# Reordering the last pair's down projection so that its combine shares start earlier, with the evacuation of both halves on the scalar engine

A Trainium2 kernel in raw Bass, reviewed for correctness before it was run.

## The reference

~~~python
import math
import jax, jax.numpy as jnp
from jax import lax
import numpy as np
D_MODEL = 1024
BATCH = 1
SEQ = 256
DEPTH = 1
DEC_BATCH = 8
DEC_SEQ = 4
PAST_LEN = 2048
PAGE_SIZE = 128
D_PLE = 256
MIX_A = D_MODEL // 2
MIX_B = D_MODEL - MIX_A
H_A = 4
DV_A = MIX_A // H_A
DK_A = DV_A // 2
H_B = 4
DV_B = MIX_B // H_B
DK_B = DV_B
N_EXPERTS = 32
TOP_K = 4
D_FF = D_MODEL
SWIGLU_LIMIT = 7.0
SWIGLU_ALPHA = 1.702
CHUNK = 64
EXPERT_BLOCK = 128
LN_EPS = 1e-5
NORM_EPS = 1e-6
LB_FLOOR = 1e-20
DEEPNORM_ALPHA = (2 * DEPTH) ** 0.25
DEEPNORM_BETA = (8 * DEPTH) ** -0.25
SPLIT_SIZES = (H_A * DK_A, H_A * DK_A, MIX_A, MIX_A, H_A, H_A, H_B * DK_B, H_B * DK_B, MIX_B, MIX_B)
N_IN = sum(SPLIT_SIZES)
SPLIT_POINTS = tuple(int(s) for s in np.cumsum(SPLIT_SIZES)[:-1])
kernel_name = 'mlstm_hgrn2_moe_deepnorm_step'
def _layernorm(x, g, b):
    xf = x.astype(jnp.float32)
    mu = jnp.mean(xf, axis=-1, keepdims=True)
    var = jnp.mean(jnp.square(xf - mu), axis=-1, keepdims=True)
    y = (xf - mu) * lax.rsqrt(var + LN_EPS) * g.astype(jnp.float32) + b.astype(jnp.float32)
    return y.astype(x.dtype)
def _head_rmsnorm(h, g):
    H, Dv = h.shape[-2:]
    h = h * lax.rsqrt(jnp.mean(jnp.square(h), axis=-1, keepdims=True) + NORM_EPS)
    return h * g.astype(jnp.float32).reshape(H, Dv)
def _chunk_len(T):
    return CHUNK if T % CHUNK == 0 else T
def _to_chunks(a, L):
    B, T = a.shape[:2]
    return jnp.swapaxes(a.reshape((B, T // L, L) + a.shape[2:]), 0, 1)
def _from_chunks(a):
    nc, B, L = a.shape[:3]
    return jnp.swapaxes(a, 0, 1).reshape((B, nc * L) + a.shape[3:])
def _masked_exp(log_v, mask):
    return jnp.where(mask, jnp.exp(jnp.where(mask, log_v, 0.0)), 0.0)
def _mlstm_scan(q, k, v, i_log, f_log, C0, n0, m0):
    T = q.shape[1]
    L = _chunk_len(T)
    causal = jnp.tril(jnp.ones((L, L), dtype=bool))[None, :, :, None]
    def step(carry, xs):
        C, n, m = carry
        qc, kc, vc, ic, fc = xs
        b = jnp.cumsum(fc, axis=1)
        m_t = jnp.maximum(b + m[:, None], b + lax.cummax(ic - b, axis=1))
        inter = jnp.exp(b + m[:, None] - m_t)
        log_d = b[:, :, None] - b[:, None, :] + ic[:, None, :] - m_t[:, :, None]
        d = _masked_exp(log_d, causal)
        s = jnp.einsum('bthd,bshd->btsh', qc, kc) * d
        num = jnp.einsum('btsh,bshv->bthv', s, vc) + inter[..., None] * jnp.einsum('bthd,bhdv->bthv', qc, C)
        den = jnp.sum(s, axis=2) + inter * jnp.einsum('bthd,bhd->bth', qc, n)
        h = num / jnp.maximum(jnp.abs(den), jnp.exp(-m_t))[..., None]
        m_new = m_t[:, -1]
        w = jnp.exp(b[:, -1:] - b + ic - m_new[:, None])
        decay = jnp.exp(b[:, -1] + m - m_new)
        C = decay[..., None, None] * C + jnp.einsum('bsh,bshd,bshv->bhdv', w, kc, vc)
        n = decay[..., None] * n + jnp.einsum('bsh,bshd->bhd', w, kc)
        return (C, n, m_new), h
    xs = tuple(_to_chunks(a, L) for a in (q, k, v, i_log, f_log))
    (C, n, m), h = lax.scan(step, (C0, n0, m0), xs)
    return _from_chunks(h), C, n, m
def _hgrn2_scan(q, k, v, f_log, S0):
    T = q.shape[1]
    L = _chunk_len(T)
    causal = jnp.tril(jnp.ones((L, L), dtype=bool))[None, :, :, None, None]
    def step(S, xs):
        qc, kc, vc, fc = xs
        g = jnp.cumsum(fc, axis=1)
        dec = _masked_exp(g[:, :, None] - g[:, None, :], causal)
        a = jnp.sum(qc[:, :, None] * kc[:, None] * dec, axis=-1)
        o = jnp.einsum('btsh,bshv->bthv', a, vc) + jnp.einsum('bthd,bhdv->bthv', qc * jnp.exp(g), S)
        g_last = g[:, -1]
        S = jnp.exp(g_last)[..., None] * S + jnp.einsum('bshd,bshv->bhdv', kc * jnp.exp(g_last[:, None] - g), vc)
        return S, o
    xs = tuple(_to_chunks(a, L) for a in (q, k, v, f_log))
    S, o = lax.scan(step, S0, xs)
    return _from_chunks(o), S
def _mixer(x, C0, n0, m0, S0, w_in_l, ig_bias_l, fg_bias_l, norm_a_l, lb_l, norm_b_l, w_out_l):
    B, T, _ = x.shape
    f32 = jnp.float32
    proj = jnp.einsum('btd,dn->btn', x, w_in_l).astype(f32)
    qa, ka, va, oa, ia, fa, qb, fb, ib, gb = jnp.split(proj, SPLIT_POINTS, axis=-1)
    qa = qa.reshape(B, T, H_A, DK_A)
    ka = ka.reshape(B, T, H_A, DK_A) * (DK_A ** -0.5)
    va = va.reshape(B, T, H_A, DV_A)
    i_log = ia + ig_bias_l.astype(f32)
    f_log = jax.nn.log_sigmoid(fa + fg_bias_l.astype(f32))
    h_a, C, n, m = _mlstm_scan(qa, ka, va, i_log, f_log, C0.astype(f32), n0.astype(f32), m0.astype(f32))
    h_a = jax.nn.sigmoid(oa) * _head_rmsnorm(h_a, norm_a_l).reshape(B, T, MIX_A)
    lb = lb_l.reshape(H_B, DK_B)
    zf = fb.reshape(B, T, H_B, DK_B)
    f_log_b = jnp.logaddexp(jnp.log(jnp.maximum(lb, LB_FLOOR)), jnp.log1p(-lb) + jax.nn.log_sigmoid(zf))
    k_b = (1.0 - lb) * jax.nn.sigmoid(-zf)
    q_b = jax.nn.silu(qb).reshape(B, T, H_B, DK_B)
    v_b = ib.reshape(B, T, H_B, DV_B)
    o_b, S = _hgrn2_scan(q_b, k_b, v_b, f_log_b, S0.astype(f32))
    h_b = jax.nn.silu(gb) * _head_rmsnorm(o_b, norm_b_l).reshape(B, T, MIX_B)
    h = jnp.concatenate([h_a, h_b], axis=-1).astype(x.dtype)
    return h @ w_out_l, C, n, m, S
def _moe(x, w_router_l, b_router_l, wg, bg, wu, bu, wd, bd):
    B, T, D = x.shape
    n_tok = B * T
    xt = x.reshape(n_tok, D)
    logits = (xt @ w_router_l + b_router_l).astype(jnp.float32)
    top_v, top_i = lax.top_k(logits, TOP_K)
    gates = jax.nn.softmax(top_v, axis=-1)
    n_assign = n_tok * TOP_K
    e_flat = top_i.reshape(-1)
    order = jnp.argsort(e_flat)
    e_sorted = e_flat[order]
    tok_sorted = (order // TOP_K).astype(jnp.int32)
    gate_sorted = gates.reshape(-1)[order]
    counts = jnp.bincount(e_flat, length=N_EXPERTS)
    padded = (counts + EXPERT_BLOCK - 1) // EXPERT_BLOCK * EXPERT_BLOCK
    start = jnp.cumsum(counts) - counts
    pend = jnp.cumsum(padded)
    pstart = pend - padded
    dest = pstart[e_sorted] + jnp.arange(n_assign) - start[e_sorted]
    n_rows = -(-n_assign // EXPERT_BLOCK) * EXPERT_BLOCK + N_EXPERTS * EXPERT_BLOCK
    n_blocks = n_rows // EXPERT_BLOCK
    row_tok = jnp.zeros((n_rows,), jnp.int32).at[dest].set(tok_sorted)
    row_gate = jnp.zeros((n_rows,), jnp.float32).at[dest].set(gate_sorted)
    block_e = jnp.clip(jnp.searchsorted(pend, jnp.arange(n_blocks) * EXPERT_BLOCK, side='right'), 0, N_EXPERTS - 1)
    xin = xt[row_tok].reshape(n_blocks, EXPERT_BLOCK, D)
    def expert_block(args):
        xb, e = args
        gate = xb @ wg[e] + bg[e]
        up = xb @ wu[e] + bu[e]
        gate = jnp.minimum(gate, SWIGLU_LIMIT)
        up = jnp.clip(up, -SWIGLU_LIMIT, SWIGLU_LIMIT)
        glu = gate * jax.nn.sigmoid(gate * SWIGLU_ALPHA)
        return ((up + 1.0) * glu) @ wd[e] + bd[e]
    y_rows = lax.map(expert_block, (xin, block_e)).reshape(n_rows, D)
    y = jax.ops.segment_sum(y_rows.astype(jnp.float32) * row_gate[:, None], row_tok, num_segments=n_tok)
    return y.reshape(B, T, D).astype(x.dtype)
def setup_inputs(seed: int = 0) -> dict:
    key = jax.random.key(seed)
    ks = jax.random.split(key, 32)
    f32 = jnp.float32
    def nrm(k, shape, scale=1.0):
        return scale * jax.random.normal(k, shape, f32)
    return {
        'x_prompt': nrm(ks[0], (BATCH, SEQ, D_MODEL)),
        'x_sample': nrm(ks[1], (DEC_BATCH, DEC_SEQ, D_MODEL)),
        'state_mlstm_C': nrm(ks[2], (DEPTH, DEC_BATCH, H_A, DK_A, DV_A), 0.5),
        'state_mlstm_n': nrm(ks[3], (DEPTH, DEC_BATCH, H_A, DK_A), 0.5),
        'state_mlstm_m': nrm(ks[4], (DEPTH, DEC_BATCH, H_A)),
        'state_hgrn_S': nrm(ks[5], (DEPTH, DEC_BATCH, H_B, DK_B, DV_B), 0.5),
        'p_prompt': nrm(ks[6], (DEPTH, BATCH, SEQ, D_PLE)),
        'p_sample': nrm(ks[7], (DEPTH, DEC_BATCH, DEC_SEQ, D_PLE)),
        'ln_in_g': 1.0 + nrm(ks[8], (D_MODEL,), 0.02),
        'ln_in_b': nrm(ks[9], (D_MODEL,), 0.02),
        'w_in': nrm(ks[10], (DEPTH, D_MODEL, N_IN), D_MODEL ** -0.5),
        'mlstm_ig_bias': nrm(ks[11], (DEPTH, H_A), 0.1),
        'mlstm_fg_bias': jnp.linspace(3.0, 6.0, H_A, dtype=f32)[None, :] + nrm(ks[12], (DEPTH, H_A), 0.1),
        'mlstm_norm_g': 1.0 + nrm(ks[13], (DEPTH, MIX_A), 0.02),
        'hgrn_lb_logits': nrm(ks[14], (DEPTH, H_B * DK_B), 0.1),
        'hgrn_norm_g': 1.0 + nrm(ks[15], (DEPTH, MIX_B), 0.02),
        'w_out': nrm(ks[16], (DEPTH, D_MODEL, D_MODEL), DEEPNORM_BETA * D_MODEL ** -0.5),
        'ln1_g': 1.0 + nrm(ks[17], (DEPTH, D_MODEL), 0.02),
        'ln1_b': nrm(ks[18], (DEPTH, D_MODEL), 0.02),
        'w_router': nrm(ks[19], (DEPTH, D_MODEL, N_EXPERTS), D_MODEL ** -0.5),
        'b_router': nrm(ks[20], (DEPTH, N_EXPERTS), 0.01),
        'w_gate': nrm(ks[21], (DEPTH, N_EXPERTS, D_MODEL, D_FF), D_MODEL ** -0.5),
        'b_gate': nrm(ks[22], (DEPTH, N_EXPERTS, D_FF), 0.01),
        'w_up': nrm(ks[23], (DEPTH, N_EXPERTS, D_MODEL, D_FF), D_MODEL ** -0.5),
        'b_up': nrm(ks[24], (DEPTH, N_EXPERTS, D_FF), 0.01),
        'w_down': nrm(ks[25], (DEPTH, N_EXPERTS, D_FF, D_MODEL), DEEPNORM_BETA * D_FF ** -0.5),
        'b_down': nrm(ks[26], (DEPTH, N_EXPERTS, D_MODEL), 0.01),
        'w_ple_gate': nrm(ks[27], (DEPTH, D_MODEL, D_MODEL), D_MODEL ** -0.5),
        'w_ple_proj': nrm(ks[28], (DEPTH, D_PLE, D_MODEL), D_PLE ** -0.5),
        'ln2_g': 1.0 + nrm(ks[29], (DEPTH, D_MODEL), 0.02),
        'ln2_b': nrm(ks[30], (DEPTH, D_MODEL), 0.02),
    }
def reference(x_prompt, x_sample, state_mlstm_C, state_mlstm_n, state_mlstm_m, state_hgrn_S,
              p_prompt, p_sample, ln_in_g, ln_in_b, w_in, mlstm_ig_bias, mlstm_fg_bias,
              mlstm_norm_g, hgrn_lb_logits, hgrn_norm_g, w_out, ln1_g, ln1_b,
              w_router, b_router, w_gate, b_gate, w_up, b_up, w_down, b_down,
              w_ple_gate, w_ple_proj, ln2_g, ln2_b):
    f32 = jnp.float32
    lb_soft = jax.nn.softmax(hgrn_lb_logits.astype(f32), axis=0)
    lower_bounds = jnp.cumsum(lb_soft, axis=0) - lb_soft[0]
    def trunk(x, p, C_in, n_in, m_in, S_in):
        x = _layernorm(x, ln_in_g, ln_in_b)
        Cs, ns, ms, Ss = [], [], [], []
        for l in range(DEPTH):
            mix, C, n, m, S = _mixer(x, C_in[l], n_in[l], m_in[l], S_in[l], w_in[l], mlstm_ig_bias[l],
                                     mlstm_fg_bias[l], mlstm_norm_g[l], lower_bounds[l],
                                     hgrn_norm_g[l], w_out[l])
            x = _layernorm(DEEPNORM_ALPHA * x + mix, ln1_g[l], ln1_b[l])
            ple = jax.nn.sigmoid(x @ w_ple_gate[l]) * (p[l] @ w_ple_proj[l])
            ffn = _moe(x, w_router[l], b_router[l], w_gate[l], b_gate[l], w_up[l], b_up[l],
                       w_down[l], b_down[l])
            x = _layernorm(DEEPNORM_ALPHA * x + ffn + ple, ln2_g[l], ln2_b[l])
            Cs.append(C)
            ns.append(n)
            ms.append(m)
            Ss.append(S)
        return x, jnp.stack(Cs), jnp.stack(ns), jnp.stack(ms), jnp.stack(Ss)
    bp = x_prompt.shape[0]
    C_zero = jnp.zeros((DEPTH, bp, H_A, DK_A, DV_A), f32)
    n_zero = jnp.zeros((DEPTH, bp, H_A, DK_A), f32)
    m_zero = jnp.zeros((DEPTH, bp, H_A), f32)
    S_zero = jnp.zeros((DEPTH, bp, H_B, DK_B, DV_B), f32)
    y_prompt, C_p, n_p, m_p, S_p = trunk(x_prompt, p_prompt, C_zero, n_zero, m_zero, S_zero)
    y_sample, C_s, n_s, m_s, S_s = trunk(x_sample, p_sample, state_mlstm_C, state_mlstm_n,
                                         state_mlstm_m, state_hgrn_S)
    return (y_prompt, y_sample, C_p, n_p, m_p, S_p, C_s, n_s, m_s, S_s)
_drawn_inputs = setup_inputs
def setup_inputs(seed=0):
    import zlib
    import numpy as np
    out = dict(_drawn_inputs(seed))
    spreads = {}
    factors = {'mlstm_norm_g': 22.323,
     'hgrn_norm_g': 6.559,
     'b_router': 3.272,
     'b_gate': 24.919,
     'b_up': 36.112,
     'b_down': 8.0,
     'ln2_g': 8.433,
     'ln2_b': 8.03}
    for name, (base, spread) in spreads.items():
        noise = np.random.default_rng([zlib.crc32(name.encode()), seed]).standard_normal(out[name].shape)
        drawn = base * np.exp(spread * noise) if base else spread * noise
        out[name] = __import__('jax').numpy.asarray(drawn.astype(out[name].dtype))
    for name, factor in factors.items():
        out[name] = (out[name] * factor).astype(out[name].dtype)
    return out
~~~

## The kernel before

This version passed the check below.

Parts that the change does not touch are left out, as marked.

~~~python
from contextlib import ExitStack
import numpy as np
import concourse.bass as bass
from concourse import mybir
F32 = mybir.dt.float32
BF16 = mybir.dt.bfloat16
I32 = mybir.dt.int32
U32 = mybir.dt.uint32
U8 = mybir.dt.uint8
ALU = mybir.AluOpType
ACT = mybir.ActivationFunctionType
AX_X = mybir.AxisListType.X
P = 128
D = 1024
KT = D // P
NP, NSEQ, TS = 256, 8, 4
NS = NSEQ * TS
QW = D // 4
NT = NP + NS
TILES = [(0, P), (P, P), (NP, NS)]
H = 4
DKA, DV = 64, 128
NE, TOPK = 32, 4
DPLE = 256
BLK = 64
NPAIR = NE // 2
NXP = (NT * TOPK - 1) // BLK // 2 + 1
NEXTRA = 2 * NXP
NBLK = NE + NEXTRA
CHUNKS = [BLK * c for c in range(1, -(-NT // BLK))]
ALPHA = 2.0 ** 0.25
LN_EPS, NORM_EPS, LB_FLOOR = 1e-5, 1e-6, 1e-20
PLE_PAIR0, PLE_LAST = 5, 14
BIAS_PAIR = 3
UNITS = [(0, (0,)), (0, (1,)), (1, (0,)), (1, (1,)), (2, (0, 1))]
ROUTE_BANKS = (7, 2, 0)
ROW_BANKS, KEY_BANKS = (7, 2), (5, 6)
V_BANKS = ((6, 7, 5), (2, 3, 2))
RANK_BANK, STAT_BANK = 4, 3
FIRST_BANKS = (6, 4, 2)
LAST_UNITS, LAST_BANKS = (0, 2, 1, 3, 4), (6, 7, 4, 5, 0)
CB_BANKS = (6, 7, 6, 7, 6)
GATHERS = NPAIR - 2
LIMIT, SWIGLU_ALPHA = 7.0, 1.702
LEVELS = [1, 2, 4, 8, 16, 32, 64]
RING = 12
W_GROUPS = [2056, 1544, 0, 512, 2568, 1024, 3080]
IF_TILE, VW = 8, 129
V_B = 4 * VW
IF_COL = 1536
IN_SLOTS = 4 * len(W_GROUPS)
OUT_SLOT0 = IN_SLOTS
PRE = OUT_SLOT0 + KT
NPLACE, UNITS_PER = 6, 12
MIXED = (0, 2)
LAST = NPAIR - 1
STAGES = [(p, w) for p in range(NPAIR - 2) for w in range(3)] + \
         [(LAST - 1, 0), (LAST - 1, 1), (LAST, 0), (LAST, 1), (LAST - 1, 2), (LAST, 2)]
CF_IDENT, CF_SAME, CF_QUARTER, CF_FIRST = 0, 128, 256, 260
CF_ONES, CF_TRI, CF_HEAD, CF_PMOD, CF_IOTA, CF_SEQ, CF_TRI4 = 260, 388, 516, 1028, 1156, 1220, 1228
CF_SEQH = 1356
CF_W = 1388
GW_AT = 960
C_UNITS = [(0, 0), (0, 1), (1, 0), (1, 1)]
S_UNITS = [(0, 0), (1, 0), (2, 0), (3, 0), (0, 1), (1, 1), (2, 1), (3, 1)]
STATE_BANKS = (6, 7, 2)
# ... lines 67 to 99 left out
def trunk_step(nc, a, o):
# ... lines 101 to 112 left out
    with ExitStack() as ctx:
# ... lines 114 to 128 left out
        class Semaphores(dict):
            def __missing__(self, name):
                self[name] = ctx.enter_context(nc.semaphore(name))
                return self[name]
        S = Semaphores()
# ... lines 134 to 150 left out
        G = sb("G", [P, H, NT])
        KB, QB = sb("KB", [P, H, NT]), sb("QB", [P, H, NT])
        GB, OA = sb("GB", [P, H, NT]), sb("OA", [P, H, NT])
        QK = sb("QK", [P, 4, NT])
        T = [sb("T0", [P, H, NT])]
        EM = sb("EM", [P, H, NT])
        T += [sb(f"T{n}", [P, H, NT]) for n in (1, 2, 3)]
        V = sb("V", [P, 2, V_B + H * DV])
# ... lines 159 to 213 left out
        UA, UB = view(EM, 0, 9 * DV), view(T[1], 0, 9 * DV)
        HA, HB = T[2], T[3]
        VBA, VBB = over("VBA", [P, NSEQ * DV], "rows", 0, "rows")[:, :], view(QB, 0, NSEQ * DV)
# ... lines 217 to 238 left out
        GT = over("GT", [P, NT], "AA", 4608, "AA")
        OT = [over("OT0", [P, NT], "AA", 2496, "AA", BF16), over("OT1", [P, NT], "masks", 0, "masks", BF16),
# ... lines 241 to 243 left out
        OH = over("OH", [P, 3, 4 * BLK], "AA", 3072, "AA", BF16)
        GW = over("GW", [P, 3, 2 * BLK], "AA", GW_AT, "AA")
# ... lines 246 to 249 left out
        ps = ctx.enter_context(nc.psum_tensor("ps", [P, 8, 512], F32))
        def fill_of(stage, part, q):
            return 4 * stage + 2 * part + q - sum(stage >= n for n in (0, 2))
        def place_at(g):
            return (ring[:, 0:4, :], four[1], ring[:, 4:8, :], ring[:, 8:12, :], four[0], four[2])[g % NPLACE]
        def fill_sem(g):
            return (slot_full[0], four_full[1], slot_full[4], slot_full[8], four_full[0], four_full[2])[g % NPLACE]
        def fill_full(g):
            earlier = (3, 0, 3, 3, 0, 0)[g % NPLACE] + (g % NPLACE == 0) + (g % NPLACE == 1 and g >= 7)
            return 16 * (earlier + g // NPLACE + 1)
        def weights(stage, k, q):
            if stage in MIXED and k < 4:
                here = (k < 2) == (stage == 0)
# ... lines 263 to 319 left out
        NLV = 2 + len(LEVELS)
        LVL_TILE = {10: 0, 11: 1, 13: 2, 14: 3, 15: 4, 16: 5, 17: 6, 18: 7, 19: 8}
        NPROJ = 29
# ... lines 323 to 554 left out
        def _(pe):
# ... lines 556 to 752 left out
            def transpose_mixed(u, banks, done):
                for i in range(2):
# ... lines 755 to 757 left out
                    last.then_inc(done, 1)
                nc.tensor.transpose(ps[:, banks[2], 0:P], u[:, 8 * DV:9 * DV], ident).then_inc(done, 1)
            tiles = [(g, j) for g in range(2) for j in range(4)] + [(None, 0)] + \
                    [(g, j) for g in range(2, 7) for j in range(4)]
# ... lines 762 to 816 left out
            def project_out(i, half_way=None):
                t0, r = TILES[i]
                for k in range(KT):
# ... lines 820 to 841 left out
                    if i == 2 and k < KT - 1:
                        last.then_inc(S["slots_used"], 1)
                if i == 2:
                    pe.wait_ge(S["out_mm"], 6)
# ... lines 846 to 892 left out
            def sample_ranks():
                pe.wait_ge(S["pick_ok"], 3)
                rank(2, 2, cf[:, CF_TRI4:CF_TRI4 + P], pick[0:NS, 2, :], NE)
                mm(ps[:, RANK_BANK, P + 3 * NE:P + 4 * NE], ones[0:NS, :], pick[0:NS, 2, :],
                   start=False, stop=True).then_inc(S["rank_mm"], 1)
            def sample_rows():
                pe.wait_ge(S["partq_ok"], 3)
# ... lines 900 to 924 left out
            def ple_product(n, u):
                i, halves = UNITS[u]
                t0, r = TILES[i]
                if u == 0:
                    pe.wait_ge(S["xr_ok"], min(n + 1, KT))
                    for m in (n,) if n < KT else (n, n + 1):
                        pe.wait_ge(S[f"ple_w_in{m % 2}"], 16 * (m // 2 + 1))
                    pe.wait_ge(S["cb_added"], 5 * (PLE_PAIR0 + n if n < KT else PLE_LAST))
                if u >= 2:
                    pe.wait_ge(S["ple_added"], 5 * n + u - 1)
                units = [v for half in halves for v in columns(i, half, 6 + u % 2)]
                if n < KT:
# ... lines 937 to 943 left out
            def normed_again(k):
                pe.wait_ge(*((S["xTe_ok"], 4 + 4 * PLE_PAIR0) if k == 0 else (S["ple_added"], 5 * k - 1)))
                cols_k = slice(k * P, (k + 1) * P)
                for i in range(2):
# ... lines 948 to 950 left out
            def all_gates():
                pe.wait_ge(S["cb_added"], 5 * BIAS_PAIR)
                for i, (t0, r) in enumerate(TILES):
                    last = nc.tensor.transpose(ps[0:NE, 6, t0:t0 + r], gate_of[0:r, i, 0:NE], ident[0:r, 0:r])
# ... lines 955 to 967 left out
            def beside_down(p, k):
# ... lines 969 to 972 left out
                if PLE_PAIR0 <= p < PLE_PAIR0 + KT and 1 <= k <= 5:
                    if k == 1:
                        pe.wait_ge(S["xTe_ok"], 4 + 4 * min(p + 1, GATHERS))
                    ple_product(p - PLE_PAIR0, k - 1)
            def gather(k0, nk, bank, c0, w):
                for k in range(k0, k0 + nk):
                    out, cols_k = ps[:, bank, (k - k0) * w:(k - k0 + 1) * w], slice(k * P, (k + 1) * P)
# ... lines 980 to 983 left out
                last.then_inc(S["rows_mm"], 1)
            def gates_to_rows(bank):
                for i, (t0, r) in enumerate(TILES):
                    last = nc.tensor.transpose(ps[:, bank, t0:t0 + r], GW[0:r, i, :], ident[0:r, 0:r])
                last.then_inc(S["gt_mm"], 1)
            def last_h(k):
                if k == 3:
                    for half in range(2):
                        h_transposes(LAST, half, half)
            def combine_split(n, ot):
                i, halves = (n // 2, (n % 2,)) if n < 4 else (2, (0, 1))
                t0, r = TILES[i]
                for q in range(3):
                    for half in halves:
                        for out, c in columns(i, half, CB_BANKS[n]):
                            last = mm(out, ot[:, t0:t0 + r], z[q][:, c], start=q == 0, stop=q == 2)
                last.then_inc(S["cb_mm"], 1)
            def combine_unit(n, gt, bank=None):
                bank = CB_BANKS[n] if bank is None else bank
                i, halves = (n // 2, (n % 2,)) if n < 4 else (2, (0, 1))
                t0, r = TILES[i]
                for half in halves:
                    for out, c in columns(i, half, bank):
                        last = mm(out, gt[:, t0:t0 + r], y_s[:, c], start=True, stop=True)
                last.then_inc(S["cb_mm"], 1)
            def products(p, bank0, lhs, w, sel_p, after_k, done, halves_last=False):
                for half in range(2 if w < 2 else 0):
                    mm(ps[:, bank0 + half, :], sel_p[:, :, :].rearrange("p q s -> p (q s)"),
                       bias3[:, w, half * 512:(half + 1) * 512], start=True, stop=False)
                stage = STAGES.index((p, w)) if isinstance(p, int) else len(STAGES) + w
                def one_half(k, half):
                    for q in range(2):
                        last = mm(ps[64 * q:64 * q + 64, bank0 + half, :], lhs(k, q),
                                  weights(stage, k, q)[:, half * 512:(half + 1) * 512],
                                  start=w == 2 and k == 0, stop=k == KT - 1)
                        if k == KT - 1:
                            last.then_inc(done, 1)
                        elif half == 1 and (k == 3 or stage in MIXED and k == 1):
                            last.then_inc(S["slots_used"], 1)
                for k in range(KT):
                    if stage in MIXED and k < 4:
                        if k == (0 if stage == 0 else 2):
                            g = 0 if stage == 0 else 7
                            pe.wait_ge(fill_sem(g), fill_full(g))
                        elif k % 2 == 0:
                            for q in range(2):
                                pe.wait_ge(two_full[q], 16 * (1 + MIXED.index(stage)))
                    elif stage == len(STAGES) - 1 and k == 6:
                        for q in range(2):
                            pe.wait_ge(slot_full[1 + q], 64)
                    elif k % 4 == 0:
                        for g in (fill_of(stage, k // 4, q) for q in range(2)):
                            if isinstance(p, int):
                                pe.wait_ge(fill_sem(g), fill_full(g))
                            else:
                                pe.wait_ge(fill_sem(g), (p - NPAIR) * 32 + fill_full(g))
                    for half in range(2):
                        if halves_last and k == KT - 2 and half == 1:
                            continue
                        if halves_last and k == KT - 1 and half == 1:
                            one_half(k - 1, 1)
                        one_half(k, half)
                    after_k(k)
            def x_cols(g, c0):
                return lambda k, q: rows_x(g, k)[:, c0 + 64 * q:c0 + 64 * q + 64]
            def h_transposes(p, half, bank):
                pe.wait_ge(S["h_ok"], p * 2 + 2)
                for j in range(4):
                    c = (4 * half + j) * P
                    last = nc.tensor.transpose(ps[:, bank, j * P:(j + 1) * P], y_s[:, c:c + P], ident)
                last.then_inc(S["ht_mm"], 1)
            def nothing(k):
                pass
            def beside_gate(p, k):
                if p == 0:
                    if k in (1, 3):
                        if k == 1:
                            pe.wait_ge(S["OH_ok"], 1)
                            pe.wait_ge(S["st_ok"], 2)
                        gather(2 * (k - 1), 4, 4 + k // 2, 128, 128)
                    if k == 3:
                        pe.wait_ge(S["xTe_ok"], 2)
# ... lines 1066 to 1075 left out
                elif 2 <= k <= 6:
                    n = k - 2
                    if n == 0:
                        pe.wait_ge(S["z_by_dve"], 2 * p)
                        pe.wait_ge(S["OT_ok"], p)
                    if n < 2:
# ... lines 1082 to 1086 left out
                        if p > PLE_PAIR0:
                            pe.wait_ge(S["ple_added"], 5 * (min(p - PLE_PAIR0, KT) + (p > PLE_LAST)))
                        if p == 1:
                            pe.wait_ge(S["GT_ok"], 2)
                            pe.wait_ge(S["OT_ok"], 2)
                    else:
                        pe.wait_ge(S["cb_added"], 5 * (p - 1) + n - 1)
                    combine_split(n, OT[(p - 1) % 3])
            def later_rows(p, n):
                g = p // 2 + 1
                pe.wait_ge(S["OH_ok"], g + 1)
                if n < 2:
                    pe.wait_ge(S["cb_added"], 5 * p)
                    if p == 0:
                        pe.wait_ge(S["GT_ok"], 2)
# ... lines 1102 to 1121 left out
            for p in range(NPAIR):
# ... lines 1123 to 1128 left out
                products(p, 0, lhs, 0, sel[p % 2], lambda k: beside_gate(p, k), S["gate_mm"])
                pe.wait_ge(S["GT_ok"], min(p, GATHERS) + 2)
                if p:
                    pe.wait_ge(S["OT_ok"], min(p + 2, LAST))
                if p == 0:
                    pe.wait_ge(S["n_ok"], 1)
                products(p, 2, lhs, 1, sel[p % 2], lambda k: beside_up(p, k), S["up_mm"])
                if p >= LAST - 1:
                    continue
                for half in range(2):
                    h_transposes(p, half, half)
                if p < GATHERS:
                    pe.wait_ge(S["GW_ok"], p + 3)
                    gates_to_rows(2)
                if p >= 1:
                    pe.wait_ge(S["z_by_dve"], 2 * p)
                if p == 0:
                    pe.wait_ge(S["xTe_ok"], 4)
                pe.wait_ge(S["hTe_ok"], 2 * p + 2)
                products(p, 4, lambda k, q: hTe[:, k, 64 * q:64 * q + 64], 2, sel[p % 2],
                         lambda k: beside_down(p, k), S["y_mm"])
            def beside_last_down(k):
                if 2 <= k <= 6:
                    if k == 2:
                        pe.wait_ge(S["ple_added"], 5 * (KT + 1))
                        pe.wait_ge(S["z_by_dve"], 2 * LAST)
                    else:
                        pe.wait_ge(S["cb_added"], 5 * (LAST - 1) + max(k - 3, 0))
                    combine_split(k - 2, OT[(LAST - 1) % 3])
            pe.wait_ge(S["hTe_ok"], 2 * LAST)
            products(LAST - 1, 4, lambda k, q: hTe[:, k, 64 * q:64 * q + 64], 2, sel[(LAST - 1) % 2],
                     lambda k: last_h(k), S["y_mm"])
            pe.wait_ge(S["hTe_ok"], 2 * LAST + 2)
            products(LAST, 2, lambda k, q: hTe_last[:, k, 64 * q:64 * q + 64], 2, sel[LAST % 2],
                     beside_last_down, S["y_mm"], True)
            pe.wait_ge(S["cb_added"], 5 * LAST)
            pe.wait_ge(S["y_ok"], 1)
            for n, bank in zip(LAST_UNITS, LAST_BANKS):
                if n == 1:
                    pe.wait_ge(S["y_half"], 1)
                combine_unit(n, GT, bank)
            row_stats(3)
            with pe.If(extra > 0):
                with pe.Fori(0, NXP) as j:
                    with pe.If(extra > j):
                        p = j + NPAIR
                        pe.wait_ge(S["cb_added"], j * 5 + 5 * NPAIR)
                        pe.wait_ge(S["OH_ok"], j + (NPAIR // 2 + 1))
                        for n in range(2):
                            gather(4 * n, 4, 5 + n, 0, 128)
                        pe.wait_ge(S["GW_ok"], j + (NPAIR + 1))
                        gates_to_rows(7)
                        pe.wait_ge(S["xTe_ok"], j * 2 + (4 * GATHERS + 6))
                        pe.wait_ge(S["sel_ok"], j + (NPAIR + 1))
                        products(p, 0, x_cols(0, 0), 0, sel[0], nothing, S["gate_mm"])
                        products(p, 2, x_cols(0, 0), 1, sel[0], nothing, S["up_mm"])
                        for half in range(2):
                            h_transposes(p, half, half)
                        pe.wait_ge(S["hTe_ok"], j * 2 + (2 * NPAIR + 2))
                        products(p, 4, lambda k, q: hTe[:, k, 64 * q:64 * q + 64], 2, sel[0], nothing, S["y_mm"])
                        pe.wait_ge(S["GT_ok"], j + (NPAIR + 1))
                        pe.wait_ge(S["y_ok"], j + 2)
                        for n in range(5):
                            if n >= 2:
                                pe.wait_ge(S["cb_added"], j * 5 + (5 * NPAIR + n - 1))
                            combine_unit(n, GT)
                row_stats(4)
        @block.scalar
        def _(act):
            step = Steps(act, S["act_steps"])
            def f(out, in_, func, **kw):
                return nc.scalar.activation(out, in_, func, **kw)
            def norm_scale(i, n):
                act.wait_ge(S["ln_var"], n)
                f(mv[:, i, 2:3], mv[:, i, 1:2], ACT.Sqrt, bias=eps[:, 0:1]).then_inc(S["ln_std"], 1)
            def copy_quarters(g, b):
                for n, v in enumerate((g, b)):
                    for q in range(4):
                        rows_q = slice(q * NS, (q + 1) * NS)
                        last = f(ln_q[rows_q, n, :], v[rows_q, q * QW:(q + 1) * QW], ACT.Copy)
                last.then_inc(S["ln_q_ok"], 1)
            def copy_xT(i, first, bank0):
                t0, r = TILES[i]
                for q in range(2):
# ... lines 1213 to 1216 left out
                    else:
                        dst, src = xT4[:, q:KT:2, :, :], src.unsqueeze(2).to_broadcast([P, 4, 4, NS])
                    f(dst, src, ACT.Copy).then_inc(S["xT_ok"], 1)
            act.wait_ge(S["setup"], 1)
            f(sums[:, 0:1], eps[:, 0:1], ACT.Sqrt)
# ... lines 1222 to 1252 left out
            for c, (buf, j) in enumerate(dest):
                act.wait_ge(S["proj_mm"], c + 1)
                if buf is None:
                    for row, lo in ((0, 0), (2, 64), (3, 96)):
                        step(f(rows[:, row, :], ps[lo:lo + H, c % 2, 0:NT], ACT.Copy))
                    f(rows[:, 1, :], ps[32:32 + H, c % 2, 0:NT], ACT.Copy).then_inc(S["proj_ok"], 1)
                elif buf is GB:
                    f(buf[:, j, :], ps[:, c % 2, 0:NT], ACT.Sigmoid).then_inc(S["gb_sig"], 1)
                elif buf is OA:
                    f(buf[:, j, :], ps[:, c % 2, 0:NT], ACT.Sigmoid).then_inc(S["proj_ok"], 1)
                else:
                    f(buf[:, j, :], ps[:, c % 2, 0:NT], ACT.Copy,
                      scale=DKA ** -0.5 if buf is QK and j >= 2 else 1.0).then_inc(S["proj_ok"], 1)
                if c == 1:
                    act.wait_ge(S["ln1_in"], 32)
# ... lines 1268 to 1277 left out
                if c == 7:
                    act.wait_ge(S["proj_ok"], 8)
                    f(T[2][:, :, :], QB[:, :, :], ACT.Sigmoid).then_inc(S["gates_by_act"], 1)
                    act.wait_ge(S["pt_mm"], 1)
                    f(pT[:, :, :], ps[:, 6:8, 0:NT], ACT.Copy).then_inc(S["pT_ok"], 1)
                    act.wait_ge(S["gates_by_dve"], 3)
                    f(G[:, :, :], G[:, :, :], ACT.Ln).then_inc(S["gates_by_act"], 1)
# ... lines 1285 to 1312 left out
                if c == 22:
                    act.wait_ge(S["qk_mm"], 2)
                    f(KBq[:, :], ps[:, 3, 0:DV], ACT.Copy).then_inc(S["v_ok"], 1)
                    f(KAq[:, :], ps[:, 3, DV:DV + DKA], ACT.Copy, scale=colsq[:, 1:2]).then_inc(S["v_ok"], 1)
                    act.wait_ge(S["numA_mm"], 1)
                    for n in range(8):
# ... lines 1319 to 1335 left out
            def part(i, q):
# ... lines 1337 to 1340 left out
                if i < 2:
                    f(xb[:, i, q, :], rests[:, i, :] if q else x1[:, i, :], ACT.Copy).then_inc(S["part_ok"], 1)
                else:
                    f(xbq[:, q, :], rest_q[:, :] if q else x1q[:, :], ACT.Copy).then_inc(S["partq_ok"], 1)
            def copy_sample_rows():
                for n in range(2):
                    act.wait_ge(S["row_mm"], n + 1)
                    f(xb_s[:, :].rearrange("r (k p) -> r k p", k=KT)[:, :, 64 * n:64 * n + 64],
                      by_step(ps[0:3 * NS, ROW_BANKS[n], :]), ACT.Copy).then_inc(S["part_ok"], 1)
            for h in range(H):
                f(T[0][:, h, 0:NP], G[:, h, 0:NP], ACT.Exp, scale=-1.0, bias=G[:, h, NP - 1:NP]).then_inc(S["kd_exp"], 1)
# ... lines 1352 to 1358 left out
            for i in range(2):
                f(KBt[:, i, :], ps[:, KEY_BANKS[i], :], ACT.Copy).then_inc(S["kbt_ok"], 1)
            def state_out(n):
                act.wait_ge(S["st_mm"], n + 1)
                if n == 0:
                    f(sp_s, ps[:, 5, :], ACT.Copy).then_inc(S["st_ok"], 1)
                elif n == 1:
                    f(cp_s, ps[:, 6, 0:2 * DV], ACT.Copy).then_inc(S["st_ok"], 1)
            def gates(i):
                r = TILES[i][1]
# ... lines 1369 to 1385 left out
            def copy_rows(n, dst, src):
                act.wait_ge(S["rows_mm"], n + 1)
                f(dst, src.rearrange("p (k s) -> p k s", k=dst.shape[1]), ACT.Copy).then_inc(S["xTe_ok"], 1)
            def copy_gates(n, bank):
                act.wait_ge(S["gt_mm"], n + 1)
                if n:
                    act.wait_ge(S["GT_ok"], n)
                f(GT[:, :], ps[:, bank, 0:NT], ACT.Copy, accum_out=slot_gate[:, n % 3:n % 3 + 1]).then_inc(S["GT_ok"], 1)
            def swish(p):
                act.wait_ge(S["gl_ok"], p + 1)
                f(h_s[:, :], g_s[:, :], ACT.Sigmoid, scale=SWIGLU_ALPHA).then_inc(S["sg_ok"], 1)
            def copy_h(p, dst=hTe, bank0=0):
                for half in range(2):
                    act.wait_ge(S["ht_mm"], p * 2 + (half + 1))
                    f(dst[:, 4 * half:4 * half + 4, :], ps[:, bank0 + half, :].rearrange("p (j s) -> p j s", j=4),
                      ACT.Copy).then_inc(S["hTe_ok"], 1)
            def split_y(p):
                act.wait_ge(S["y_mm"], p * 4 + 4)
                f(z[0][:, :], ps[:, 4:6, :].rearrange("p b n -> p (b n)"), ACT.Copy,
                  scale=slot_gate[:, p % 3:p % 3 + 1]).then_inc(S["z_by_act"], 1)
                act.wait_ge(S["z_by_dve"], 2 * p + 1)
                f(z[1][:, :], y_s[:, :], ACT.Copy).then_inc(S["z_by_act"], 1)
            def copy_y(p):
                act.wait_ge(S["y_mm"], p * 4 + 4)
                f(y_s[:, :], ps[:, 4:6, :].rearrange("p b n -> p (b n)"), ACT.Copy).then_inc(S["y_ok"], 1)
            for n in range(2):
                copy_rows(n, xTe0[:, 4 * n:4 * n + 4, 0:128], ps[:, ROW_BANKS[n], :])
            for p in range(NPAIR):
# ... lines 1414 to 1416 left out
                if 1 <= p < LAST:
                    split_y(p - 1)
                    if p == PLE_LAST:
                        for i, (_, r) in enumerate(TILES):
                            act.wait_ge(S["ple_added"], 5 * KT)
                            f(embeds(i), embeds(i), ACT.Sigmoid).then_inc(S["ple_sig"], 1)
                elif p == 0:
# ... lines 1424 to 1427 left out
                swish(p)
                if p == BIAS_PAIR:
                    act.wait_ge(S["pt_mm"], 2)
                    f(gates_T[:, :], ps[0:NE, 6, 0:NT], ACT.Copy).then_inc(S["pT_ok"], 1)
                for n in range(4):
                    if p < GATHERS:
                        k = 4 * (p % 2) + n
                        if p == 0 and n == 0:
                            act.wait_ge(S["st_out"], 16 * 7)
                        copy_rows(4 + 4 * p + n, rows_x((p // 2 + 1) % 2, k).unsqueeze(1), ps[:, 6 + n % 2, 0:256])
                copy_h(p, *((hTe_last, 0) if p == LAST else (hTe, 4 if p == LAST - 1 else 0)))
                if p < GATHERS:
                    copy_gates(p + 2, 2)
                if PLE_PAIR0 - 1 <= p < PLE_PAIR0 - 1 + KT:
                    k = p - PLE_PAIR0 + 1
                    act.wait_ge(S["xr_mm"], k + 1)
                    f(xT2[k % 2][:, :], ps[:, 7, 0:NT], ACT.Copy).then_inc(S["xr_ok"], 1)
            split_y(LAST - 1)
            act.wait_ge(S["z_by_dve"], 2 * LAST)
            act.wait_ge(S["y_mm"], 4 * LAST + 2)
            f(y_s[:, 0:512], ps[:, 2, :], ACT.Copy).then_inc(S["y_ok"], 1)
            act.wait_ge(S["ln3_in"], 32)
            copy_quarters(ln2_g, ln2_b)
            with act.If(extra > 0):
                with act.Fori(0, NXP) as j:
                    with act.If(extra > j):
                        p = j + NPAIR
                        for n in range(2):
                            act.wait_ge(S["rows_mm"], j * 2 + (4 * GATHERS + 5 + n))
                            f(xTe0[:, 4 * n:4 * n + 4, 0:128], ps[:, 5 + n, :].rearrange("p (k s) -> p k s", k=4),
                              ACT.Copy).then_inc(S["xTe_ok"], 1)
                        act.wait_ge(S["gt_mm"], j + (NPAIR + 1))
                        f(GT[:, :], ps[:, 7, 0:NT], ACT.Copy).then_inc(S["GT_ok"], 1)
                        swish(p)
                        copy_h(p)
                        copy_y(p)
            for i in range(3):
                norm_scale(i, 7 + i)
        @block.vector
        def _(dve):
            step = Steps(dve, S["dve_steps"])
            tt, ts, stt = nc.vector.tensor_tensor, nc.vector.tensor_scalar, nc.vector.scalar_tensor_tensor
            step(nc.vector.memset(eps[:, 0:1], LN_EPS))
            step(nc.vector.memset(eps[:, 1:2], NORM_EPS))
            nc.vector.memset(eps[:, 2:3], 1.0).then_inc(S["setup"], 1)
            def tile_stats(i, done=None):
                x = tokens(i)
                for q in range(2 if i < 2 else 1):
# ... lines 1476 to 1572 left out
            dve.wait_ge(S["proj_ok"], 4)
            ts(G[:, :, :], G[:, :, :], -43.5, None, ALU.max).then_inc(S["gates_by_dve"], 1)
            dve.wait_ge(S["gates_by_act"], 2)
            step(nc.vector.reciprocal(lb[:, 2, :], lb[:, 1, :]))
# ... lines 1577 to 1764 left out
            def gate_b(j):
                dve.wait_ge(S["gb_sig"], j + 1)
                stt(GB[:, j, :], ps[:, (25 + j) % 2, 0:NT], gains[:, 1, j:j + 1], GB[:, j, :],
                    ALU.mult, ALU.mult).then_inc(S["gb_ok"], 1)
            def mixed(u_mm, banks, gate_t, dst, done):
                for i, (t0, r) in enumerate(TILES):
                    dve.wait_ge(u_mm, i + 1)
                    tt(dst[:, :, t0:t0 + r], ps[:, banks[i], 0:H * r].rearrange("p (h t) -> p h t", h=H),
                       gate_t[:, :, t0:t0 + r], ALU.mult).then_inc(done, 1)
            def state_add(n):
                dve.wait_ge(S["old_ok"], 1 if n < len(C_UNITS) else 2 + (n - len(C_UNITS)) // H)
                dve.wait_ge(S["state_mm"], n + 1)
                old = state_of(n)
# ... lines 1778 to 1877 left out
            def add_shares(p):
                for n in range(5):
# ... lines 1880 to 1882 left out
                    x = tokens(i)[:, c]
                    tt(x, x, ps[:, CB_BANKS[n], 0:512 if i < 2 else QW], ALU.add).then_inc(S["cb_added"], 1)
            def split_rest(p):
                dve.wait_ge(S["z_by_act"], 2 * p + 1)
                stt(y_s[:, :], ps[:, 4:6, :].rearrange("p b n -> p (b n)"), slot_gate[:, p % 3:p % 3 + 1], z[0][:, :],
                    ALU.mult, ALU.subtract).then_inc(S["z_by_dve"], 1)
                dve.wait_ge(S["z_by_act"], 2 * p + 2)
                tt(z[2][:, :], y_s[:, :], z[1][:, :], ALU.subtract).then_inc(S["z_by_dve"], 1)
            def slot_tokens(n, bank):
                dve.wait_ge(S["GT_ok"], n + 1)
                ts(OT[n % 3][:, :], ps[:, bank, 0:NT], 0.0, None, ALU.is_gt).then_inc(S["OT_ok"], 1)
            def gate_half(p):
                dve.wait_ge(S["gate_mm"], p * 4 + 4)
# ... lines 1896 to 1898 left out
            def up_half(p):
                dve.wait_ge(S["gs_ok"], p + 1)
                for half in range(2):
                    dve.wait_ge(S["up_mm"], p * 4 + (2 * half + 2))
                    c = slice(half * 512, (half + 1) * 512)
                    ts(h_s[:, c], ps[:, 2 + half, :], LIMIT, -LIMIT, ALU.min, ALU.max).then_inc(S["u_ok"], 1)
                    dve.wait_ge(S["u_ok"], p * 2 + (half + 1))
                    if isinstance(p, int) and p == LAST and half == 0:
# ... lines 1907 to 1909 left out
            def ple_take(n):
                for u, (i, halves) in enumerate(UNITS):
# ... lines 1912 to 1918 left out
                    else:
                        last = tt(sum_, sum_, new, ALU.mult if n == KT else ALU.add)
                    last.then_inc(S["ple_added"], 1)
            def add_biases():
                for n, (i, halves) in enumerate(UNITS):
# ... lines 1924 to 1926 left out
            def add_embeds():
                dve.wait_ge(S["ple_added"], 5 * (KT + 1))
                for i, (_, r) in enumerate(TILES):
                    step(tt(tokens(i), tokens(i), embeds(i), ALU.add))
# ... lines 1931 to 1967 left out
            for p in range(NPAIR):
# ... lines 1969 to 1986 left out
                if p == LAST - 1:
                    dve.wait_ge(S["y_mm"], 4 * p)
                    selector(LAST, sel[LAST % 2])
                if p == PLE_LAST:
                    ple_take(KT)
                up_half(p)
                if p == PLE_LAST:
                    add_embeds()
                if p + 1 < GATHERS:
                    dve.wait_ge(S["gt_mm"], p + 3)
                    slot_tokens(p + 2, 2)
                    if p % 2 == 1:
                        dve.wait_ge(S["rows_mm"], 8 + 4 * p)
                        one_hot((p + 1) // 2 + 1)
                    gate_matrix(p + 3)
                if 1 <= p < LAST - 1:
                    dve.wait_ge(S["y_mm"], 4 * p)
                    selector(p + 1, sel[(p + 1) % 2])
                if p == BIAS_PAIR:
                    add_biases()
                if PLE_PAIR0 <= p < PLE_PAIR0 + KT:
                    ple_take(p - PLE_PAIR0)
            split_rest(LAST - 1)
            add_shares(LAST - 1)
            dve.wait_ge(S["y_mm"], 4 * LAST + 4)
            nc.vector.tensor_copy(y_s[:, 512:D], ps[:, 3, :]).then_inc(S["y_half"], 1)
            for m, (n, bank) in enumerate(zip(LAST_UNITS, LAST_BANKS)):
                dve.wait_ge(S["cb_mm"], 5 * LAST + m + 1)
                i, half = n // 2, n % 2
                x = xs[:, i, half * 512:half * 512 + 512] if i < 2 else xq[:, :]
                tt(x, x, ps[:, bank, 0:512 if i < 2 else QW], ALU.add).then_inc(S["cb_added"], 1)
                dve.wait_ge(S["cb_added"], 5 * LAST + m + 1)
                step(nc.vector.bn_stats(lns[:, i, half, :], x))
            spread_stats()
            with dve.If(extra > 0):
                with dve.Fori(0, NXP) as j:
                    with dve.If(extra > j):
                        dve.wait_ge(S["cb_added"], j * 5 + 5 * NPAIR)
                        for q in range(2):
                            e = dve.value_load(blk_ci[0:1, bass.ds(j * 2 + (NE + q), 1)], min_val=0, max_val=NE)
                            ts(row_of[:, :, bass.ds(e, 1)], row_of[:, :, bass.ds(e, 1)], -float(BLK), None,
                               ALU.add).then_inc(S["row_moved"], 1)
                            dve.wait_ge(S["row_moved"], j * 2 + (q + 1))
                            one = OH[:, :, q * BLK:(q + 1) * BLK]
                            last = tt(one, rows_iota.unsqueeze(1).to_broadcast([P, 3, BLK]),
                                      row_of[:, :, bass.ds(e, 1)].to_broadcast([P, 3, BLK]), ALU.is_equal)
                            last.then_inc(S["OH_part"], 1)
# ... lines 2034 to 2045 left out
                        add_shares(j + NPAIR)
                dve.wait_ge(S["cb_added"], extra * 5 + 5 * NPAIR)
                for i in range(3):
                    tile_stats(i, lambda last: last.then_inc(S["stats_anew"], 1))
                dve.wait_ge(S["stats_anew"], 5)
                spread_stats()
# ... lines 2052 to 2057 left out
_INS = ["x_prompt", "x_sample", "state_mlstm_C", "state_mlstm_n", "state_mlstm_m", "state_hgrn_S", "p_prompt",
# ... lines 2059 to 2061 left out
_OUTS = [(1, 256, 1024), (8, 4, 1024), (1, 1, 4, 64, 128), (1, 1, 4, 64), (1, 1, 4), (1, 1, 4, 128, 128),
         (1, 8, 4, 64, 128), (1, 8, 4, 64), (1, 8, 4), (1, 8, 4, 128, 128)]
def kernel(**inputs):
# ... lines 2065 to 2071 left out
    for name, value in given:
        v = _np.ascontiguousarray(value)
        arrays[f"in_{name}"] = v
        aps[name] = nc.dram_tensor(f"in_{name}", v.shape, _mybir.dt.from_np(v.dtype), kind="ExternalInput").ap()
    outs = [nc.dram_tensor(f"out_{n}", shape, _mybir.dt.float32, kind="ExternalOutput").ap()
# ... lines 2077 to 2081 left out
~~~

## The change

The tail of the expert loop is rearranged so that the tensor engine finishes the first half of the last down projection early and adds the first output shares while the second half is still being multiplied. The products of the last pair are written out in an explicit order through `last_products`, with the previous pair's five shares and the last pair's first two shares placed between them. The scalar engine now copies both halves of the result into `y_s` and counts them on `y_ok`. `LAST_BANKS` is permuted so that the first two shares use banks that are already free.

~~~diff
--- before.py
+++ after.py
@@ -37,9 +37,9 @@
 ROW_BANKS, KEY_BANKS = (7, 2), (5, 6)
 V_BANKS = ((6, 7, 5), (2, 3, 2))
 RANK_BANK, STAT_BANK = 4, 3
 FIRST_BANKS = (6, 4, 2)
-LAST_UNITS, LAST_BANKS = (0, 2, 1, 3, 4), (6, 7, 4, 5, 0)
+LAST_UNITS, LAST_BANKS = (0, 2, 1, 3, 4), (4, 5, 6, 7, 0)
 CB_BANKS = (6, 7, 6, 7, 6)
 GATHERS = NPAIR - 2
 LIMIT, SWIGLU_ALPHA = 7.0, 1.702
 LEVELS = [1, 2, 4, 8, 16, 32, 64]
@@ -1005,9 +1005,9 @@
                 for half in halves:
                     for out, c in columns(i, half, bank):
                         last = mm(out, gt[:, t0:t0 + r], y_s[:, c], start=True, stop=True)
                 last.then_inc(S["cb_mm"], 1)
-            def products(p, bank0, lhs, w, sel_p, after_k, done, halves_last=False):
+            def products(p, bank0, lhs, w, sel_p, after_k, done):
                 for half in range(2 if w < 2 else 0):
                     mm(ps[:, bank0 + half, :], sel_p[:, :, :].rearrange("p q s -> p (q s)"),
                        bias3[:, w, half * 512:(half + 1) * 512], start=True, stop=False)
                 stage = STAGES.index((p, w)) if isinstance(p, int) else len(STAGES) + w
@@ -1027,22 +1027,15 @@
                             pe.wait_ge(fill_sem(g), fill_full(g))
                         elif k % 2 == 0:
                             for q in range(2):
                                 pe.wait_ge(two_full[q], 16 * (1 + MIXED.index(stage)))
-                    elif stage == len(STAGES) - 1 and k == 6:
-                        for q in range(2):
-                            pe.wait_ge(slot_full[1 + q], 64)
                     elif k % 4 == 0:
                         for g in (fill_of(stage, k // 4, q) for q in range(2)):
                             if isinstance(p, int):
                                 pe.wait_ge(fill_sem(g), fill_full(g))
                             else:
                                 pe.wait_ge(fill_sem(g), (p - NPAIR) * 32 + fill_full(g))
                     for half in range(2):
-                        if halves_last and k == KT - 2 and half == 1:
-                            continue
-                        if halves_last and k == KT - 1 and half == 1:
-                            one_half(k - 1, 1)
                         one_half(k, half)
                     after_k(k)
             def x_cols(g, c0):
                 return lambda k, q: rows_x(g, k)[:, c0 + 64 * q:c0 + 64 * q + 64]
@@ -1146,28 +1139,59 @@
                     pe.wait_ge(S["xTe_ok"], 4)
                 pe.wait_ge(S["hTe_ok"], 2 * p + 2)
                 products(p, 4, lambda k, q: hTe[:, k, 64 * q:64 * q + 64], 2, sel[p % 2],
                          lambda k: beside_down(p, k), S["y_mm"])
-            def beside_last_down(k):
-                if 2 <= k <= 6:
-                    if k == 2:
-                        pe.wait_ge(S["ple_added"], 5 * (KT + 1))
-                        pe.wait_ge(S["z_by_dve"], 2 * LAST)
-                    else:
-                        pe.wait_ge(S["cb_added"], 5 * (LAST - 1) + max(k - 3, 0))
-                    combine_split(k - 2, OT[(LAST - 1) % 3])
+            def share_before_last(n):
+                if n == 0:
+                    pe.wait_ge(S["ple_added"], 5 * (KT + 1))
+                    pe.wait_ge(S["z_by_dve"], 2 * LAST)
+                else:
+                    pe.wait_ge(S["cb_added"], 5 * (LAST - 1) + n - 1)
+                combine_split(n, OT[(LAST - 1) % 3])
+            def last_share(m):
+                pe.wait_ge(S["y_ok"], 1 + m // 2)
+                if m == 2:
+                    pe.wait_ge(S["cb_added"], 5 * LAST)
+                combine_unit(LAST_UNITS[m], GT, LAST_BANKS[m])
             pe.wait_ge(S["hTe_ok"], 2 * LAST)
             products(LAST - 1, 4, lambda k, q: hTe[:, k, 64 * q:64 * q + 64], 2, sel[(LAST - 1) % 2],
                      lambda k: last_h(k), S["y_mm"])
             pe.wait_ge(S["hTe_ok"], 2 * LAST + 2)
-            products(LAST, 2, lambda k, q: hTe_last[:, k, 64 * q:64 * q + 64], 2, sel[LAST % 2],
-                     beside_last_down, S["y_mm"], True)
-            pe.wait_ge(S["cb_added"], 5 * LAST)
-            pe.wait_ge(S["y_ok"], 1)
-            for n, bank in zip(LAST_UNITS, LAST_BANKS):
-                if n == 1:
-                    pe.wait_ge(S["y_half"], 1)
-                combine_unit(n, GT, bank)
+            def last_products(k, half):
+                for q in range(2):
+                    last = mm(ps[64 * q:64 * q + 64, 2 + half, :], hTe_last[:, k, 64 * q:64 * q + 64],
+                              weights(len(STAGES) - 1, k, q)[:, half * 512:(half + 1) * 512], start=k == 0, stop=k == KT - 1)
+                    if k == KT - 1:
+                        last.then_inc(S["y_mm"], 1)
+                    elif half == 1 and k == 3:
+                        last.then_inc(S["slots_used"], 1)
+            for q in range(2):
+                g = fill_of(len(STAGES) - 1, 0, q)
+                pe.wait_ge(fill_sem(g), fill_full(g))
+            for k in range(4):
+                for half in range(2):
+                    last_products(k, half)
+                if k >= 2:
+                    share_before_last(k - 2)
+            for q in range(2):
+                g = fill_of(len(STAGES) - 1, 1, q)
+                pe.wait_ge(fill_sem(g), fill_full(g))
+            for k in (4, 5):
+                last_products(k, 0)
+                share_before_last(k - 2)
+            for q in range(2):
+                pe.wait_ge(slot_full[1 + q], 64)
+            for k in (6, 7):
+                last_products(k, 0)
+            share_before_last(4)
+            for k in (4, 5):
+                last_products(k, 1)
+            for m in range(2):
+                last_share(m)
+            for k in (6, 7):
+                last_products(k, 1)
+            for m in range(2, 5):
+                last_share(m)
             row_stats(3)
             with pe.If(extra > 0):
                 with pe.Fori(0, NXP) as j:
                     with pe.If(extra > j):
@@ -1186,9 +1210,9 @@
                             h_transposes(p, half, half)
                         pe.wait_ge(S["hTe_ok"], j * 2 + (2 * NPAIR + 2))
                         products(p, 4, lambda k, q: hTe[:, k, 64 * q:64 * q + 64], 2, sel[0], nothing, S["y_mm"])
                         pe.wait_ge(S["GT_ok"], j + (NPAIR + 1))
-                        pe.wait_ge(S["y_ok"], j + 2)
+                        pe.wait_ge(S["y_ok"], j + 3)
                         for n in range(5):
                             if n >= 2:
                                 pe.wait_ge(S["cb_added"], j * 5 + (5 * NPAIR + n - 1))
                             combine_unit(n, GT)
@@ -1445,8 +1469,10 @@
             split_y(LAST - 1)
             act.wait_ge(S["z_by_dve"], 2 * LAST)
             act.wait_ge(S["y_mm"], 4 * LAST + 2)
             f(y_s[:, 0:512], ps[:, 2, :], ACT.Copy).then_inc(S["y_ok"], 1)
+            act.wait_ge(S["y_mm"], 4 * LAST + 4)
+            f(y_s[:, 512:D], ps[:, 3, :], ACT.Copy).then_inc(S["y_ok"], 1)
             act.wait_ge(S["ln3_in"], 32)
             copy_quarters(ln2_g, ln2_b)
             with act.If(extra > 0):
                 with act.Fori(0, NXP) as j:
@@ -2007,10 +2033,9 @@
                 if PLE_PAIR0 <= p < PLE_PAIR0 + KT:
                     ple_take(p - PLE_PAIR0)
             split_rest(LAST - 1)
             add_shares(LAST - 1)
-            dve.wait_ge(S["y_mm"], 4 * LAST + 4)
-            nc.vector.tensor_copy(y_s[:, 512:D], ps[:, 3, :]).then_inc(S["y_half"], 1)
+            dve.wait_ge(S["cb_added"], 5 * LAST)
             for m, (n, bank) in enumerate(zip(LAST_UNITS, LAST_BANKS)):
                 dve.wait_ge(S["cb_mm"], 5 * LAST + m + 1)
                 i, half = n // 2, n % 2
                 x = xs[:, i, half * 512:half * 512 + 512] if i < 2 else xq[:, :]
~~~

## The check

The check is the build for the chip, then a run in the instruction-level simulator with its race detector on. The run must end, and the outputs must be finite and agree with the reference within bounds. The ways it can end:

A. it passes
B. a data race: two accesses to the same memory (SBUF, PSUM or DRAM) that nothing orders, a PSUM bank conflict among them
C. a semaphore race: a wait that different increments can meet, or an increment or clear that is not ordered with a wait and can change what the wait sees
D. deadlock or hang: instructions wait on each other for ever, whether the build finds the cycle, the simulator stops, or the run times out
E. NaN or inf turns up in an output or on the way
F. wrong values: finite, but they differ from the reference by more than the check allows
G. a read of memory that was never written or still holds another tile's data, or an access out of bounds
H. the build refuses the kernel: no space, an operand or instruction that the hardware rules do not allow, or a check of the builder such as low-precision accumulation
I. the chip stops the program with an error

## The review, before the run

`LAST` is 15, so `5 * LAST` is 75 and `4 * LAST` is 60.

**PSUM banks.** The last products write banks 2 and 3. The first two last shares write banks 4 and 5, which held pair 14's result. ACT reads those banks in `split_y(LAST - 1)` and DVE reads them in `split_rest`. `share_before_last(0)` waits `z_by_dve` ≥ 30, and DVE reaches 30 only after waiting on `z_by_act`, so both reads come first. Shares 2 and 3 write banks 6 and 7 after `pe.wait_ge(S["cb_added"], 5 * LAST)`. Bank 0 held the transposes of h, which were copied out before `hTe_ok` reached 32. ACT reads bank 2 while PE writes bank 3, and those are different banks. Safe.

**`share_before_last`.** Its waits of `5 * (LAST - 1) + n - 1` equal the old `max(k - 3, 0)` form for n = 1 to 4. Safe.

**Weights.** The `fill_of` waits come before k = 0 and k = 4, and `slot_full[1 + q]` ≥ 64 comes before k = 6, as before. `slots_used` still gets two increments, at k = 3, half 1. Every (k, half) is issued exactly once, with `start` at k = 0 and `stop` at k = 7. Safe.

**`y_mm`.** Half 0 brings it to 62 and half 1 to 64. ACT waits for exactly `4 * LAST + 2` and `4 * LAST + 4`. Safe.

**`y_s`.** ACT overwrites it after `z_by_dve` ≥ 30, when DVE's last read is done. Shares 0 and 1 are units 0 and 2, both of the first half, and need only columns 0:512. Safe.

**DVE tail.** `cb_mm` goes to 75 through the previous pair's shares and then one per last share, in `LAST_UNITS` order. The added wait on `cb_added` ≥ 75 is met by DVE's own additions. Safe.

**`y_ok`, the place that deserves the least trust.** PE waits `pe.wait_ge(S["y_ok"], 1 + m // 2)` for m = 0 to 4, which gives 1, 1, 2, 2, 3. Before the extra loop there are two increments: the copy of `ps[:, 2, :]` and the new copy of `ps[:, 3, :]`.

The only other visible incrementer is `copy_y`, which ACT calls inside the extra loop. The old code points to no hidden increment. It waited for 1 here and for `j + 2` after the first `copy_y`, which fits exactly one increment before the loop. The new `j + 3` agrees with exactly two.

For m = 4, the sample unit covering both halves, PE therefore waits for a third increment that nothing issues. With `extra` at 0, `copy_y` never runs. With `extra` above 0, `copy_y` waits for `y_mm` from products that PE issues only after this wait. Either way PE stops before the last `combine_unit`.

DVE then waits for ever at `cb_mm` ≥ 80, so `spread_stats` and the final norm never run. The bound should have been capped at 2, since unit 4 needs just the two halves.

Nothing traced before that point gives a race or an illegal operand. The matmul and copy forms are those already in use, and the arithmetic is unchanged.

Chances: A 2%, B 2%, C 1%, D 92%, E 0.5%, F 1%, G 0.5%, H 0.5%, I 0.5%.

Forecast: D

## The result

The version deadlocked.

~~~text
DeadlockException: Deadlock detected!
simulate(): machine quiescent with 31 timeline(s) still parked — deadlock:
  core 0 I-5290: parked on DeviceAcquire { device: Engine { engine: PE, component: WAIT_STAGE }, role: OTHER, parts: DeviceParts { mask: 65535, mode: 0 } }
  core 0 I-5290: parked on SemWait { wait: SyncWait { sync_type: semaphore, id: 223, ant_name: Some("y_ok"), wait_mode: sem_ge_imm, wait_value: Some(3), wait_reg: None }, receive_overhead_ns: 29 }
  core 0 I-5291: parked on DeviceAcquire { device: Engine { engine: PE, component: WAIT_STAGE }, role: OTHER, parts: DeviceParts { mask: 65535, mode: 0 } }
  core 0 I-5292: parked on DeviceAcquire { device: Engine { engine: PE, component: WAIT_STAGE }, role: OTHER, parts: DeviceParts { mask: 65535, mode: 0 } }
  core 0 I-5293: parked on DeviceAcquire { device: Engine { engine: PE, component: WAIT_STAGE }, role: OTHER, parts: DeviceParts { mask: 65535, mode: 0 } }
  core 0 I-5295: parked on DeviceAcquire { device: Engine { engine: PE, component: WAIT_STAGE }, role: OTHER, parts: DeviceParts { mask: 65535, mode: 0 } }
  core 0 I-5297: parked on DeviceAcquire { device: Engine { engine: PE, component: WAIT_STAGE }, role: OTHER, parts: DeviceParts { mask: 65535, mode: 0 } }
  core 0 I-6254: parked on SemWait { wait: SyncWait { sync_type: semaphore, id: 137, ant_name: Some("ln_var"), wait_mode: sem_ge_imm, wait_value: Some(7), wait_reg: None }, receive_overhead_ns: 8 }
  core 0 I-6256: parked on DeviceAcquire { device: Engine { engine: Activation, component: WAIT_STAGE }, role: OTHER, parts: DeviceParts { mask: 65535, mode: 0 } }
  core 0 I-6258: parked on DeviceAcquire { device: Engine { engine: Activation, component: WAIT_STAGE }, role: OTHER, parts: DeviceParts { mask: 65535, mode: 0 } }
  core 0 I-757: parked on SemWait { wait: SyncWait { sync_type: semaphore, id: 128, ant_name: Some("x_norm"), wait_mode: sem_ge_imm, wait_value: Some(7), wait_reg: None }, receive_overhead_ns: 0 }
  core 0 I-7591: parked on SemWait { wait: SyncWait { sync_type: semaphore, id: 218, ant_name: Some("cb_mm"), wait_mode: sem_ge_imm, wait_value: Some(80), wait_reg: None }, receive_overhead_ns: 7 }
  core 0 I-7593: parked on DeviceAcquire { device: Engine { engine: DVE, component: WAIT_STAGE }, role: OTHER, parts: DeviceParts { mask: 65535, mode: 0 } }
  core 0 I-7595: parked on DeviceAcquire { device: Engine { engine: DVE, component: WAIT_STAGE }, role: OTHER, parts: DeviceParts { mask: 65535, mode: 0 } }
[cut]
~~~

## The repair

A later version passed the same check. Against the failing version:

~~~diff
--- before.py
+++ after.py
@@ -1142,19 +1142,19 @@
                          lambda k: beside_down(p, k), S["y_mm"])
             def share_before_last(n):
                 if n == 0:
                     pe.wait_ge(S["ple_added"], 5 * (KT + 1))
                     pe.wait_ge(S["z_by_dve"], 2 * LAST)
                 else:
                     pe.wait_ge(S["cb_added"], 5 * (LAST - 1) + n - 1)
                 combine_split(n, OT[(LAST - 1) % 3])
             def last_share(m):
-                pe.wait_ge(S["y_ok"], 1 + m // 2)
+                pe.wait_ge(S["y_ok"], 1 + (m >= 2))
                 if m == 2:
                     pe.wait_ge(S["cb_added"], 5 * LAST)
                 combine_unit(LAST_UNITS[m], GT, LAST_BANKS[m])
             pe.wait_ge(S["hTe_ok"], 2 * LAST)
             products(LAST - 1, 4, lambda k, q: hTe[:, k, 64 * q:64 * q + 64], 2, sel[(LAST - 1) % 2],
                      lambda k: last_h(k), S["y_mm"])
             pe.wait_ge(S["hTe_ok"], 2 * LAST + 2)
             def last_products(k, half):
                 for q in range(2):
~~~

## Why

**The fault.** The helper `last_share(m)` begins with `pe.wait_ge(S["y_ok"], 1 + m // 2)`, and PE calls it for m = 0 to 4. The bounds are 1, 1, 2, 2 and 3.

On the way to these calls `y_ok` receives two increments, both from ACT. One follows the copy of `ps[:, 2, :]` into `y_s[:, 0:512]`. The other follows the new copy of `ps[:, 3, :]` into `y_s[:, 512:D]`.

The only other increment printed is in `copy_y`, which ACT calls inside `with act.If(extra > 0)`. The earlier version fits this count. It waited for 1 before the loop and `j + 2` after the first `copy_y`, which fits one increment before the loop. The run confirms it for this version: with both ACT increments made, a wait for 3 was still unmet.

**Order of events.** In PE's code order the tail is shares 0 and 1, the second-half products for k = 6 and 7, then shares 2, 3 and 4, then `row_stats(3)`, then the extra loop. PE passes the first four bounds. At m = 4 it meets a bound of 3 with the semaphore at 2. This is the reported wait on `y_ok` with `wait_value: Some(3)`.

In DVE's code order, the loop over the last units comes before `spread_stats()`. DVE waits there for `5 * LAST + m + 1`, which at m = 4 is 75 + 5 = 80. The previous pairs give `cb_mm` 75 and four last shares give 79. The fifth must come from the `combine_unit` behind PE's stuck wait. This is the reported `cb_mm` wait for 80.

In ACT's code order, both copies come first, then `copy_quarters`, the extra loop and `norm_scale(i, 7 + i)`. ACT is parked on `ln_var` for 7, the bound of the first of these last calls. It had therefore passed both increments and the extra block, so in this run ACT did not enter the block.

The root is thus a wait that no remaining instruction can satisfy. DVE waits for PE, and PE waits for nobody.

With `extra` above 0 it would also stop (not run). `copy_y` lies behind waits on PE products that PE issues only after the same wait.

**The repair.** One line changes: `pe.wait_ge(S["y_ok"], 1 + (m >= 2))`. The bounds become 1, 1, 2, 2, 2. This cures the fault and does not merely silence the check. Unit 4 is the sample tile, whose `halves` are `(0, 1)`, so it needs both halves of `y_s`. The value 2 says exactly that both have been copied.

The repair leaves the rest of the change as it was: the bank order in `LAST_BANKS`, the product order, the second ACT copy, the added DVE wait and the `j + 3` bound. None of them causes the stall. The later version passed with them.

**Not settled.** The increments of `ln_var` and `x_norm` and the body of `spread_stats` are left out of the listing. That those two parked waits follow from DVE's stop is therefore likely but not shown. The `j + 3` bound agrees with two prior increments, but the failing run did not reach it, and nothing shows that the passing run did.

## On a chip

It would hang a chip as well, because PE would wait for a semaphore value that no instruction produces. This rests on the increments and waits in the code, and on the Trainium skill's page "Debugging Trainium Hangs", which lists unsatisfiable semaphore waits among the causes of kernel hangs. It was not run on a chip.

## The review in hindsight

The review found the fault and forecast the right letter. The deciding step was to write the bound out for every m, "which gives 1, 1, 2, 2, 3", and to set it beside the number of increments before the extra loop.

It also handled the possibility of an unseen increment. The old pair of bounds, 1 here and `j + 2` later, pointed to a count of one before the change, and the new `j + 3` agreed with two. It then checked that `copy_y` could not supply the third in either case of `extra`.

The predicted stop of DVE at `cb_mm` ≥ 80 matches the tool's message. The places it called safe, such as the banks, `y_mm` and the order of writes to `y_s`, are consistent with the later version, which keeps them and passes. No real flaw shows.

## What to carry to other kernels

When a wait bound becomes a formula of a loop index, write out its value for every trip, the last one above all, and compare it with the number of increments that can happen before that point. A formula that steps up in pairs takes one more step on the last trip of an odd count, and here no increment stood behind that step. Bounds that the same change shifts elsewhere, such as a loop bound raised by one, show how many increments the author expected and give a second count to check against; the increments themselves still have to be counted in the code.
